# A change to a kernel

A Trainium2 kernel in raw Bass. Each change is traced through the code before it is run; then its result is given, and at the end why.

## The inputs

From the reference program:

~~~python
D_MODEL = 1024
BATCH = 1
SEQ = 256
DEPTH = 1
DEC_BATCH = 8
DEC_SEQ = 1
PAST_LEN = 256
PAGE_SIZE = 128
HEAD_DIM = 64
N_HEADS = D_MODEL // HEAD_DIM
ATTN_WIDTH = N_HEADS * HEAD_DIM
ROT_DIM = HEAD_DIM // 4
ROPE_THETA = 500000.0
MOBA_BLOCK = 256
MOBA_TOPK = 3
Q_CHUNK = 64
SSM_HEAD_DIM = 64
SSM_WIDTH = D_MODEL
SSM_HEADS = SSM_WIDTH // SSM_HEAD_DIM
SSM_GROUPS = 2
D_STATE = 128
CONV_W = 4
SSD_CHUNK = 128
CONV_DIM = SSM_WIDTH + 2 * SSM_GROUPS * D_STATE
MIX_WIDTH = ATTN_WIDTH + SSM_WIDTH
IN_COLS = 3 * ATTN_WIDTH + SSM_WIDTH + CONV_DIM + SSM_HEADS
PEER_HEADS = 8
PEER_NKEYS = 128
PEER_EXPERTS = PEER_NKEYS * PEER_NKEYS
PEER_QDIM = 256
PEER_TOPK = 16
PEER_CHUNK = 256
EPS = 1e-6
NEG_INF = -1e30
kernel_name = 'hybrid_moba_ssd_peer_step'
~~~

The reference program's inputs, by name, type and shape:

~~~text
x_prompt: float32 [1, 256, 1024]
x_sample: float32 [8, 1, 1024]
cache_k: float32 [1, 20, 128, 16, 64]
cache_v: float32 [1, 20, 128, 16, 64]
page_table: int32 [8, 2]
state_conv: float32 [1, 8, 3, 1536]
state_ssm: float32 [1, 8, 16, 64, 128]
g_mix: float32 [1, 1024]
w_in: float32 [1, 1024, 5648]
conv_w: float32 [1, 4, 1536]
conv_b: float32 [1, 1536]
dt_bias: float32 [1, 16]
a_log: float32 [1, 16]
d_skip: float32 [1, 16]
g_attn: float32 [1, 1024]
g_ssd: float32 [1, 1024]
w_out: float32 [1, 2048, 1024]
g_ffn: float32 [1, 1024]
peer_wq: float32 [1, 1024, 2048]
peer_keys: float32 [1, 8, 2, 128, 128]
peer_u: float32 [1, 16384, 1024]
peer_v: float32 [1, 16384, 1024]
g_final: float32 [1024]
~~~

## The kernel

This version passes the check below. Parts that the changes do not touch are left out, as marked.

~~~python
import math
from contextlib import ExitStack
import numpy as np
import concourse.bass as bass
from concourse import mybir
ALU = mybir.AluOpType
ACT = mybir.ActivationFunctionType
F32 = mybir.dt.float32
F32R = mybir.dt.float32r
BF16 = mybir.dt.bfloat16
U32 = mybir.dt.uint32
I32 = mybir.dt.int32
AX_X = mybir.AxisListType.X
P = 128
D = 1024
KD = D // P
TP = 256
NB = 8
NT = TP + NB
TT = TP // P
TILES = TT + 1
HD = 64
NH = 16
PAST = 256
PAGE = 128
NPG = PAST // PAGE
ROT = HD // 4
GROUPS = 2
# ... lines 29 to 31 left out
Q0, K0, V0 = (Z0 + KD * n for n in (1, 2, 3))
B0, C0 = X0 + KD, X0 + KD + GROUPS
PROJ = 4 * KD + CONV_CH
MIXC = 2 * KD
PH = 8
NKEY = 128
TOPK = 16
RING = 4
HS, NS = 4, 6
N_IN, N_OUT, N_Q = PROJ, KD * MIXC // KD, 2 * PH
EPS = 1e-6
SCALE = HD ** -0.5
# ... lines 44 to 49 left out
NPIECE = 2 * NKEY * D // PIECE
TG = 4
NTG = NT // TG
R0 = 60
# ... lines 54 to 60 stand in the diff
def constants():
    c = np.zeros((P, C_ALL), np.float32)
    c[:, C_ID:C_ID + P] = np.eye(P)
# ... lines 64 to 69 left out
    for h in (0, HD):
        for r in range(half):
            c[h + r, C_SWAP + h + half + r] = c[h + half + r, C_SWAP + h + r] = 1.0
            c[h + r, C_ROPC:C_ROPC + NT] = c[h + half + r, C_ROPC:C_ROPC + NT] = np.cos(ang[r])
            c[h + r, C_ROPS:C_ROPS + NT] = -np.sin(ang[r])
            c[h + half + r, C_ROPS:C_ROPS + NT] = np.sin(ang[r])
    i = np.arange(P)
    later = np.where(i[None, :] > i[:, None], np.float32(NEG), np.float32(0))
    c[:, C_AM:C_AM + P] = later
# ... lines 79 to 84 stand in the diff
            sel[2 * ch + p // HD, ch, p] = 1.0
    return c, sel
def build(nc, t):
    ctx = ExitStack()
    with ctx:
        def sb(name, shape, dt=F32, where=ctx):
            return where.enter_context(nc.sbuf_tensor(name, shape, dt))
        def ps(name, where, shape=(P, 512)):
            return where.enter_context(nc.psum_tensor(name, list(shape), F32))
        stage_sems = []
        def sem(name):
# ... lines 96 to 103 left out
        cst = sb("cst", [P, C_LAST])
# ... lines 105 to 109 left out
        ident = cst[:, C_ID:C_ID + P]
        ones = cst[:, C_ONE:C_ONE + P]
        iota = cst[:, C_IOTA:C_IOTA + P]
        ring_full = [lasting(f"ring_full{s}") for s in range(RING)]
        ring_used = [lasting(f"ring_used{s}") for s in range(RING)]
        def chain(eng, name):
            s, n = sem(name), [0]
            def link(*ins):
                for x in ins:
                    x.then_inc(s, 1)
                n[0] += len(ins)
                eng.wait_ge(s, n[0])
# ... lines 122 to 124 left out
            def link(*ins):
                for x in ins:
                    x.then_inc(s, 1)
                n[0] += len(ins)
                eng.wait_ge(s, base + n[0])
            return link
        def opened(eng, *sems):
            for s in sems:
                eng.sem_inc(s, 1)
        def load_ring(sp, i):
            for s in range(RING):
                sp.wait_ge(ring_used[s], i + 1)
                sp.dma_start(ring[:, s], t["w_ring"][i * RING + s].rearrange("p (a b) -> p a b", a=KD)
# ... lines 138 to 146 stand in the diff
        tail_s = sb("tail_s", [P, CONV_CH, NB, CONV_W - 1], where=st)
        tail_p = sb("tail_p", [P, CONV_CH, CONV_W - 1], where=st)
        acs = sb("acs", [NH, TP], where=st)
        tokh = sb("tokh", [P, TT, 3, NH], where=st)
        dd = sb("dd", [NH, 2, NB], where=st)
        xn = sb("xn", [P, KD, NT], where=st)
        rstd = sb("rstd", [P, 2, NT], where=st)
        wdt = sb("wdt", [P, KD, NH], where=st)
        hs = sb("hs", [P, HS, NB, P], where=st)
        bcb = sb("bcb", [P, 2, GROUPS, NB, P], where=st)
        room = sb("room", [P, NS * D], where=st)
        att = sb("att", [P, 2 * NT + TP + 6 * P + 6 * P], where=st)
# ... lines 159 to 180 stand in the diff
            n = math.prod(shape)
            names = "abcde"[:len(shape)]
            flat = flat[:, at:at + n]
            if len(shape) == 1:
                return flat
            return flat.rearrange(f"p ({' '.join(names)}) -> p {' '.join(names)}", **dict(zip(names[1:], shape[1:])))
        wide = bcb[:].rearrange("p a g b n -> p (a g b n)")
        sq, sel = part(wide, 0, KD, NT), part(wide[0:NH], KD * NT, KD, P)
        sq_att = part(wide, 0, KD, NT)
        sq_ssd = xn
        pages = part(room, 0, NS, D)
# ... lines 192 to 197 left out
        cs4 = part(room, spot + CONV_CH * NB * CONV_W, CONV_CH, NB, CONV_W)
        cvs = part(room, spot + 2 * CONV_CH * NB * CONV_W, CONV_CH, NB)
        dtw = part(att[0:NH], 0, 6, NT)
        tmp = part(att, 0, 2, NT)
        vtok = part(att, 2 * NT, TT, P)
# ... lines 203 to 216 stand in the diff
            outs[0] += n
            return eng.dma_start(dst, src).then_inc(out_done, 16)
        x_in = [sem(f"x_in{n}") for n in range(4)]
        (cst_in, par_in, wdt_in, cmx_in, sel_in, old_in, ptab_in) = map(sem, (
            "cst_in", "par_in", "wdt_in", "cmx_in", "sel_in", "old_in", "ptab_in"))
        squared, summed, var1, root1, normed, pj_copied = map(sem, ("squared", "summed", "var1", "root1", "normed", "pj_copied"))
        dt_ready, dt_a, dt_b, dt_c, dt_d, dec_in, dd_exp, te_in, te_out, acs_ready, tok_ready, tok_copied = map(sem, (
            "dt_ready", "dt_a", "dt_b", "dt_c", "dt_d", "dec_in", "dd_exp", "te_in", "te_out", "acs_ready", "tok_ready",
            "tok_copied"))
        conv_done, silu_done, convs_done, silus_done, cb_ready, cb_copied, dd_done, dds_done, xdt_done, ex_done, bc_done, bc_out = map(
            sem, ("conv_done", "silu_done", "convs_done", "silus_done", "cb_ready", "cb_copied", "dd_done", "dds_done",
                  "xdt_done", "ex_done", "bc_done", "bc_out"))
        hs_full = [sem(f"hs_full{s}") for s in range(HS)]
        hs_out = [sem(f"hs_out{s}") for s in range(HS)]
        decayed, fed, st_done, ys_done = map(sem, ("decayed", "fed", "st_done", "ys_done"))
        rows, x_turned, bcd, x_copied, xw_ready, d_ready, eb_ready, e_ready, w_ready, hb_ready, h0_copied, h1_done, y_ready, y_done = map(
            sem, ("rows", "x_turned", "bcd", "x_copied", "xw_ready", "d_ready", "eb_ready", "e_ready", "w_ready", "hb_ready",
                  "h0_copied", "h1_done", "y_ready", "y_done"))
        swapped, sw_free, qk_ready, s_ready, maxed, expd, p_ready, p_turned, pt_copied, o_ready, o_copied = map(sem, (
# ... lines 236 to 244 stand in the diff
             "sq_l", "sum_l", "var_l", "root_l", "mixed_l", "res_done", "sq8", "sum8", "var8", "root8"))
        N_SPREAD = 2 * GROUPS * NB * P // 512
        CT = [CONV_CH - 4 + n for n in range(4)] + list(range(KD))
        N_PAGES = 2 * NB * NPG
        with nc.Block() as block:
            @block.sync
            def _(sp):
                for n in range(4):
                    sp.dma_start(res[:, 2 * n:2 * n + 2], t["x"][:, 2 * n:2 * n + 2]).then_inc(x_in[n], 16)
                def tile(i):
                    s = i % RING
                    sp.wait_ge(ring_used[s], i // RING + 1)
                    sp.dma_start(ring[:, s], t["w_ring"][i].rearrange("p (a b) -> p a b", a=KD)).then_inc(ring_full[s], 16)
                def state(c):
                    s = c % HS
                    if c >= HS:
                        sp.wait_ge(hs_out[s], 16 * (c // HS))
                        sp.wait_ge(ys_done, c - HS + 1)
                    sp.dma_start(hs[:, s], t["state_ssm"][:, c]).then_inc(hs_full[s], 16)
                def state_out(c):
                    sp.wait_ge(st_done, c + 1)
                    sp.dma_start(t["ssm_s"][:, c], hs[:, c % HS]).then_inc(hs_out[c % HS], 16)
                def page(n):
                    if n >= NS:
                        sp.wait_ge(page_used, n - NS + 1)
# ... lines 270 to 272 left out
                    sp.dma_start(pages[:, n % NS], cache[bass.ds(at, 1)].rearrange("a p n -> p (a n)")
                                 ).then_inc(page_full[n % NS], 16)
                for i in range(CONV_CH):
                    tile(i)
                    if i == 3:
                        sp.dma_start(ptab[:], t["page_table"]).then_inc(ptab_in, 16)
                        sp.dma_start(sel, t["sel"]).then_inc(sel_in, 16)
                    if 4 <= i < 4 + HS:
                        state(i - 4)
                for c in range(KD):
# ... lines 283 to 292 left out
                    if c == 4:
# ... lines 294 to 297 left out
                        for n in range(NS):
                            page(n)
# ... lines 300 to 305 stand in the diff
                store(sp, t["k_out"], proj[:, K0:K0 + KD])
                sp.wait_ge(pj_copied, N_IN)
                store(sp, t["v_out"], proj[:, V0:V0 + KD])
# ... lines 309 to 312 left out
                for s in range(HS):
                    sp.wait_ge(hs_out[s], 16 * (KD // HS))
                sp.wait_ge(out_done, 16 * outs[0])
            @block.gpsimd
            def _(pool):
# ... lines 318 to 326 left out
                for c in range(KD):
                    s, g = c % HS, c * GROUPS // KD
                    pool.wait_ge(hs_full[s], 16 * (c // HS) + 16)
# ... lines 330 to 332 left out
                    pool.wait_ge(st_done, c)
                    nc.gpsimd.tensor_tensor(up[:], bcb[:, 0, g], xdt[:, c].unsqueeze(2).broadcast_to([P, NB, P]), ALU.mult
                                            ).then_inc(fed, 1)
# ... lines 336 to 341 stand in the diff
                pe.wait_ge(cst_in, 16)
                for k in range(KD):
                    pe.wait_ge(squared, k // 2 + 1)
                    mm = nc.tensor.matmul(hd[0][:, 0:NT], ones, sq[:, k], start=(k == 0), stop=(k == KD - 1))
# ... lines 346 to 351 left out
                def tile(i):
                    s = i % RING
                    pe.wait_ge(ring_full[s], 16 * (i // RING) + 16)
# ... lines 355 to 358 left out
                    mm.then_inc(ring_used[s], 1)
                def spread(n):
# ... lines 361 to 368 left out
                    nc.tensor.matmul(hd[n % 2][:], ones, part(room, 512 * n, 512), start=True, stop=True).then_inc(bc_done, 1)
                def scores(c):
                    if c == 0:
                        pe.wait_ge(bc_out, N_SPREAD)
                    else:
                        pe.wait_ge(o_copied, 2 * c)
# ... lines 375 to 463 left out
                for c in range(KD):
# ... lines 465 to 478 left out
                    tile(CONV_CH + 4 * c + 3)
                    mixed(c)
# ... lines 481 to 533 stand in the diff
                    for k in range(KD):
                        mm = nc.tensor.matmul(out_bank[d][:, 0:NT], ring[:, s, k], mix[:, half * KD + k],
# ... lines 536 to 552 stand in the diff
                    pe.wait_ge(sq8, k + 1)
                    return nc.tensor.matmul(pj[0][:, 0:NT], ones, xn[:, k], start=(k == 0), stop=(k == KD - 1))
                for d in range(6):
                    out_half(N_IN + 6 + d, d, 0, False, True)
                    if d >= 2:
# ... lines 558 to 564 stand in the diff
                    out_half(N_IN + 2 * d + 1, d, 0, False, True)
                    square_sum(d - 2)
# ... lines 567 to 570 left out
            def _(act):
                act.dma_start(cst[:], t["cst"][:, 0:C_LAST]).then_inc(cst_in, 16)
# ... lines 573 to 575 left out
                act.dma_start(cmx[:], t["cst"][:, C_LAST:C_ALL]).then_inc(cmx_in, 16)
                for n in range(4):
                    act.wait_ge(x_in[n], 16)
                    nc.scalar.activation(sq[:, 2 * n:2 * n + 2], res[:, 2 * n:2 * n + 2], ACT.Square).then_inc(squared, 1)
                act.wait_ge(var1, 1)
                nc.scalar.activation(rstd[:, 0], rstd[:, 0], ACT.Sqrt).then_inc(root1, 1)
                def copy(i):
                    at = CT[i] if i < CONV_CH else (Q0, K0, V0, Z0)[(i - CONV_CH) % 4] + (i - CONV_CH) // 4
                    act.wait_ge(ring_used[i % RING], i // RING + 2)
                    nc.scalar.copy(proj[:, at, :], pj[i % 2][:, 0:NT]).then_inc(pj_copied, 1)
# ... lines 586 to 589 left out
                def silu_samples(n):
                    act.wait_ge(convs_done, n + 1)
                    a, b = ((KD, CONV_CH), (0, KD))[n]
                    nc.scalar.activation(proj[:, a:b, TP:NT], cvs[:, a:b], ACT.Silu).then_inc(silus_done, 1)
                def spread_out(n):
                    act.wait_ge(bc_done, n + 1)
                    nc.scalar.copy(wide[:, 512 * n:512 * n + 512], hd[n % 2][:]).then_inc(bc_out, 1)
                def exps(c):
                    for j in range(2):
                        act.wait_ge(maxed, 2 * c + j + 1)
                        nc.scalar.activation(sc[:, j, 0:P], sc[:, j, 0:P], ACT.Exp, bias=stat[:, j, 0:1], scale=SCALE,
                                             accum_out=stat[:, j, 2:3])
                        nc.scalar.activation(sc[:, j, P:3 * P], sc[:, j, P:3 * P], ACT.Exp, bias=stat[:, j, 1:2],
                                             scale=SCALE, accum_out=stat[:, j, 3:4]).then_inc(expd, 1)
# ... lines 604 to 611 left out
                def probs_out(c):
                    for j in range(2):
                        act.wait_ge(p_turned, 2 * c + j + 1)
                        nc.scalar.copy(pt[:, j], hd[j][:, 0:3 * P]).then_inc(pt_copied, 1)
# ... lines 616 to 622 left out
                nc.scalar.activation(dtw[:, 2], dtw[:, 1], ACT.Exp, scale=-1.0).then_inc(dt_b, 1)
                nc.scalar.activation(par[0:NH, P_ALOG:P_ALOG + 1], par[0:NH, P_ALOG:P_ALOG + 1], ACT.Exp).then_inc(dt_b, 1)
# ... lines 625 to 629 left out
                nc.scalar.activation(dd[:, 0], dd[:, 0], ACT.Exp).then_inc(dd_exp, 1)
                act.wait_ge(te_in, TT)
                nc.scalar.activation(dtw[:, 1, 0:TP], dtw[:, 0, 0:TP], ACT.Exp).then_inc(te_out, 1)
# ... lines 633 to 651 left out
                for c in range(KD):
# ... lines 653 to 660 left out
                    if c:
                        probs_out(c - 1)
                    copy(CONV_CH + 4 * c + 2)
                    act.wait_ge(hb_ready, c + 1)
                    nc.scalar.copy(h0[:], xbp[:, TP:TP + P]).then_inc(h0_copied, 1)
# ... lines 666 to 690 stand in the diff
                for d in range(KD):
                    act.wait_ge(sum_s, 1)
                    act.wait_ge(res_done, d + 1)
                    nc.scalar.activation(xn[:, d], res[:, d], ACT.Square).then_inc(sq8, 1)
# ... lines 695 to 698 left out
            def _(dve):
                own = sem("c_own")
# ... lines 701 to 704 left out
                    return count[0]
                def link(*ins):
# ... lines 707 to 714 stand in the diff
                nc.vector.reciprocal(rstd[:, 0], rstd[:, 1]).then_inc(var1, 1)
                dve.wait_ge(root1, 1)
# ... lines 717 to 719 left out
                def conv(i):
# ... lines 721 to 731 left out
                    nc.vector.scalar_tensor_tensor(out=to[:, 3:TP], in0=proj[:, c, 0:TP - 3], scalar=cw[0],
                                                   in1=to[:, 3:TP], op0=ALU.mult, op1=ALU.add).then_inc(conv_done, 1)
                def conv_samples(n):
# ... lines 735 to 743 left out
                    nc.vector.tensor_tensor(cvs[:, a:b], cvs[:, a:b], par[:, P_CB + a:P_CB + b].unsqueeze(2).broadcast_to([P, b - a, NB]),
                                            ALU.add).then_inc(convs_done, 1)
# ... lines 746 to 751 left out
                nc.vector.tensor_scalar(u, e, 1.0, None, ALU.add).then_inc(dt_c, 1)
# ... lines 753 to 843 left out
                def sample_out(c):
# ... lines 845 to 849 left out
                    nc.vector.scalar_tensor_tensor(out=mix[:, c + KD, TP:NT], in0=proj[:, c + X0, TP:NT],
                                                   scalar=par[:, P_DSK + c:P_DSK + c + 1], in1=mix[:, c + KD, TP:NT],
                                                   op0=ALU.mult, op1=ALU.add).then_inc(ys_done, 1)
                def rope(c, n):
# ... lines 854 to 858 left out
                    nc.vector.tensor_tensor(tmp[:, 1], swb[:, 0:NT], rope_s, ALU.mult).then_inc(sw_free, 1)
                    dve.wait_ge(own, first)
                    dve.wait_ge(sw_free, 2 * c + n + 1)
                    nc.vector.tensor_tensor(proj[:, at, :], tmp[:, 0], tmp[:, 1], ALU.add).then_inc(qk_ready, 1)
                def masked(c):
# ... lines 864 to 867 left out
                    for j in range(2):
# ... lines 869 to 871 left out
                        nc.vector.tensor_scalar(stat[:, j, 0:2], stat[:, j, 0:2], -SCALE, None, ALU.mult).then_inc(maxed, 1)
                    for j in range(2):
                        nc.vector.tensor_copy(vtok[:, j], hd[j][:, 3 * P:4 * P])
                def normal(c):
                    for j in range(2):
                        dve.wait_ge(expd, 2 * c + j + 1)
                        link(nc.vector.reciprocal(stat[:, j, 4:6], stat[:, j, 2:4]))
                        nc.vector.tensor_scalar(sc[:, j, 0:P], sc[:, j, 0:P], stat[:, j, 4:5], None, ALU.mult)
                        nc.vector.tensor_scalar(sc[:, j, P:3 * P], sc[:, j, P:3 * P], stat[:, j, 5:6], None, ALU.mult
                                                ).then_inc(p_ready, 1)
                head_rows(0)
                for c in range(KD):
# ... lines 884 to 887 left out
                    if c == 0:
                        dve.wait_ge(silus_done, 2)
                        dve.wait_ge(dds_done, 1)
                        nc.vector.tensor_tensor(xdt[:], proj[:, X0:X0 + KD, TP:NT], dds[:, :, 1], ALU.mult).then_inc(xdt_done, 1)
                    rope(c, 0)
                    ssd_weights(c)
                    rope(c, 1)
                    ssd_state(c)
# ... lines 896 to 939 stand in the diff
                dve.wait_ge(root_s, 1)
                for k in range(KD):
                    nc.vector.scalar_tensor_tensor(out=mix[:, KD + k], in0=mix[:, KD + k], scalar=par[:, P_GSSD + k:P_GSSD + k + 1],
                                                   in1=rr[:, 1 + k * GROUPS // KD], op0=ALU.mult, op1=ALU.mult).then_inc(mixed_s, 1)
                dve.wait_ge(root_p, 1)
                for k in range(KD):
# ... lines 946 to 960 stand in the diff
                nc.vector.tensor_tensor(mix[:, 0:KD, TP:NT], tmp6, rr[:, 0, TP:NT].unsqueeze(1).broadcast_to([P, KD, NB]), ALU.mult
                                        ).then_inc(mixed_l, 1)
                for d in range(KD):
                    i = N_IN + 6 + d if d < 6 else N_IN + 2 * d + 1
                    dve.wait_ge(ring_used[i % RING], i // RING + 2)
                    nc.vector.tensor_tensor(res[:, d, :], res[:, d, :], out_bank[d][:, 0:NT], ALU.add).then_inc(res_done, 1)
                dve.wait_ge(sum8, 1)
                link(nc.vector.tensor_scalar(rr[:, 3], pj[0][:, 0:NT], 1.0 / D, EPS, ALU.mult, ALU.add))
                nc.vector.reciprocal(rr[:, 3], rr[:, 3]).then_inc(var8, 1)
# ... lines 970 to 974 left out
        with ExitStack() as s8:
# ... lines 976 to 1014 left out
            bank = [ps(f"bank{i}", s8) for i in range(8)]
# ... lines 1016 to 1018 left out
            (keys_in, cleared, xn_done, x_split, sm_moved, found_done, exp8, sub8, g_done, back, turned8,
             ig_done, key_laid) = map(sem, (
                 "keys_in", "cleared", "xn_done", "x_split", "sm_moved", "found_done", "exp8", "sub8",
                 "g_done", "back", "turned8", "ig_done", "key_laid"))
            q_copied = [sem(f"q_copied{i}") for i in range(RING)]
            sc_ready = [sem(f"sc_ready{i}") for i in range(2)]
            sc_copied = [sem(f"sc_copied{i}") for i in range(2)]
            raw_full = [sem(f"raw_full{i}") for i in range(RAW)]
            (hi_done, lo_done, used, gelu_done, g_b, g_mm, g_out, g_kept, row_done, wg_hi, wg_done, acc_done) = map(sem, (
# ... lines 1028 to 1031 left out
            with nc.Block() as block:
                @block.sync
                def _(sp):
                    sp.dma_start(keys, t["keys"]).then_inc(keys_in, 16)
                    with sp.Fori(base + 1, base + N_Q // RING) as i:
                        load_ring(sp, i)
                    for r in range(RAW):
                        sp.wait_ge(ring_used[r // 2], base + N_Q // RING + 1)
                        sp.dma_start(raw[:, r], t["uv"][r]).then_inc(raw_full[r], 16)
                    for b in range(2):
                        sp.wait_ge(sc_copied[b], 4 * N_Q // RING + 1)
# ... lines 1043 to 1059 left out
                            pool.wait_ge(hi_done, i * RAW + (r + 1))
                            nc.gpsimd.tensor_tensor(hl[:, r % HL, 1], raw[:, r], hl[:, r % HL, 0].bitcast(F32),
                                                    ALU.subtract).then_inc(lo_done, 1)
# ... lines 1063 to 1069 stand in the diff
                            if kind == "q":
                                pe.wait_ge(ring_full[s], 16 * i + 16 * (base + 1))
                                pe.wait_ge(q_copied[s], i + 1)
                                for k in range(KD):
                                    mm = nc.tensor.matmul(qb[s][:, 0:NT], ring[:, s, k], xn[:, k], start=(k == 0), stop=(k == KD - 1))
# ... lines 1075 to 1080 stand in the diff
                                    n = min(P, NT - k * P)
                                    mm = nc.tensor.matmul(scb[b][0:n, k * P:(k + 1) * P], qst[:, s, k * P:k * P + n],
                                                          keys[:, i * RING + s, :], start=True, stop=True)
                                mm.then_inc(sc_ready[b], 1)
                    def up(turn, j, wait=True):
# ... lines 1086 to 1119 left out
                    for j in range(4):
                        up(0, j, wait=j > 1)
# ... lines 1122 to 1211 left out
                def _(dve):
# ... lines 1213 to 1318 left out
                    def add(g, ds):
# ... lines 1320 to 1368 left out
def kernel(**inputs):
# ... lines 1370 to 1382 left out
    cst, sel = constants()
    par = np.zeros((P, P_ALL), np.float32)
    for at, v in ((P_GMIX, col(x["g_mix"][0])), (P_CB, col(x["conv_b"][0])), (P_DSK, col(np.repeat(x["d_skip"][0], HD))),
                  (P_GAT, col(x["g_attn"][0])), (P_GSSD, col(x["g_ssd"][0])), (P_GFFN, col(x["g_ffn"][0])),
                  (P_GFIN, col(x["g_final"])),
                  (P_CW, x["conv_w"][0].T.reshape(CONV_CH, P, CONV_W).transpose(1, 0, 2).reshape(P, -1))):
# ... lines 1389 to 1429 left out
~~~

## The check

Each version is built for the chip and then run in the instruction-level simulator with its race detector on. The run must end, and the outputs must be finite and agree with the reference within bounds. A version can fail by a data race, a semaphore race, a deadlock, NaN or inf, wrong values, a read of memory that it has not written, or a refusal by the build. The simulator fills memory that was never written with NaN and refuses most reads of bytes that still belong to an earlier tile. The race detector takes semaphore waits and drains, with what follows from them, as order. Queue order serves between TensorE's matmuls and transposes, except in the row-tile case below; on another engine it does not order a compute instruction's write after an earlier compute instruction's read, whatever the distance. It also counts as data races, when nothing orders them, two engines on one PSUM bank and 32-partition quadrant, reads included; two matmuls from different row tiles of one tiling mode into one bank and quadrant; and two Pool instructions in which different Q7 cores both read or both write the same 16 partitions, the cores being counted from each operand's start partition. A wait on an engine's compute instruction covers its earlier compute instructions. Most reads of SBUF or PSUM bytes last written under another tensor's name are refused, padding included.

## Change 1, to the kernel above

~~~diff
--- before.py
+++ after.py
@@ -54,7 +54,9 @@
 BR, BW = 5, 130
 C_ID, C_ONE, C_IOTA, C_LAST, C_ROPC, C_ROPS, C_AM, C_CM = np.cumsum([0, P, P, P, P, NT, NT, 3 * P]).tolist()
 C_SWAP = C_LAST
-C_ALL = C_CM + P
+C_HM = C_CM + P
+C_SB = C_HM + NH
+C_ALL = C_SB + NB
 (P_GMIX, P_CW, P_CB, P_DSK, P_GAT, P_GSSD, P_GFFN, P_GFIN, P_DTB, P_ALOG) = np.cumsum(
     [0, KD, CONV_CH * CONV_W, CONV_CH, KD, KD, KD, KD, KD, 1]).tolist()
 P_ALL = P_ALOG + 1
@@ -79,6 +81,8 @@
     c[:, C_AM + 2 * P:C_AM + 3 * P] = later
     c[:, C_CM:C_CM + P] = i[None, :] >= i[:, None]
     c[:, C_IOTA:C_IOTA + P] = i[None, :]
+    c[:, C_HM:C_HM + NH] = i[:, None] % NH == np.arange(NH)[None, :]
+    c[:, C_SB:C_SB + NB] = i[:, None] // NH == np.arange(NB)[None, :]
     sel = np.zeros((NH, KD, P), np.float32)
     for ch in range(KD):
         for p in range(P):
@@ -138,9 +142,9 @@
                              ).then_inc(ring_full[s], 16)
         st = ctx.enter_context(ExitStack())
         cmx = sb("cmx", [P, C_ALL - C_LAST], where=st)
-        swap, rope_c, rope_s, amask, cmask = (
+        swap, rope_c, rope_s, amask, cmask, head_of, row_of = (
             cmx[:, at - C_LAST:at - C_LAST + n]
-            for at, n in ((C_SWAP, P), (C_ROPC, NT), (C_ROPS, NT), (C_AM, 3 * P), (C_CM, P)))
+            for at, n in ((C_SWAP, P), (C_ROPC, NT), (C_ROPS, NT), (C_AM, 3 * P), (C_CM, P), (C_HM, NH), (C_SB, NB)))
         mix = sb("mix", [P, MIXC, NT], where=st)
         proj = sb("proj", [P, PROJ, NT], where=st)
         dth = sb("dth", [NH, NT], where=st)
@@ -159,22 +163,15 @@
         u5 = sb("u5", [P, NB, P], where=st)
         up = sb("up", [P, NB, P], where=st)
         stat = sb("astat", [P, 2, 6], where=st)
-        cb = sb("cb", [P, TT, GROUPS, P], where=st)
-        btok = sb("btok", [P, TT, GROUPS, P], where=st)
-        xtok = sb("xtok", [P, TT, P], where=st)
+        ssd = sb("ssd", [P, 2 * TT * GROUPS * P + 4 * TP + 8 * P], where=st)
         row = sb("row", [NH, 2, TP], where=st)
-        dec = sb("dec", [P, 2, TP], where=st)
-        wgt = sb("wgt", [P, 2, TP], where=st)
-        eb = sb("eb", [P, 2, P], where=st)
-        cs = sb("cs", [P, 2, P], where=st)
-        xw = sb("xw", [P, TT, P], where=st)
         h0 = sb("h0", [P, P], where=st)
         h1 = sb("h1", [P, KD, P], where=st)
         dds = sb("dds", [P, KD, 2, NB], where=st)
         xdt = sb("xdt", [P, KD, NB], where=st)
-        qbd = sb("qbd", [P, NB, KD, 2], where=st)
-        pr = sb("pr", [P, NB, KD, 2], where=st)
-        a6 = sb("a6", [P, 4], where=st)
+        pick = sb("pick", [P, KD, NH], where=st)
+        qk6 = sb("qk6", [P, KD, NB], where=st)
+        s6 = sb("s6", [NH, 6, NB], where=st)
         o6 = sb("o6", [P, KD, NB], where=st)
         ptab = sb("ptab", [1, NB * NPG], I32, where=st)
         def part(flat, at, *shape):
@@ -203,14 +200,21 @@
         sc = part(att, 2 * NT + TP, 2, 3 * P)
         pt = part(att, 2 * NT + TP + 6 * P, 2, 3 * P)
         rr = part(att, 2 * NT + TP, 4, NT)
-        flat5 = u5[:].rearrange("p b n -> p (b n)")
-        st6, p6, dg = flat5[:, 0:PAST], flat5[:, PAST:2 * PAST + 1], flat5[:, 2 * PAST + 1:2 * PAST + 1 + P]
-        pts = part(up[:].rearrange("p b n -> p (b n)"), 0, NPG + 1, P)
-        tmp6 = up[:].rearrange("p b n -> p (b n)")[:, 4 * P:4 * P + KD * NB].rearrange("p (c b) -> p c b", c=KD)
+        cb, btok = part(ssd, 0, TT, GROUPS, P), part(ssd, 4 * P, TT, GROUPS, P)
+        dec, wgt, xtok = part(ssd, 8 * P, 2, TP), part(ssd, 12 * P, 2, TP), part(ssd, 16 * P, TT, P)
+        eb, cs, xw = part(ssd, 18 * P, 2, P), part(ssd, 20 * P, 2, P), part(ssd, 22 * P, TT, P)
+        p6 = part(ssd[0:NH], 0, NB, PAST)
+        flat5, flatp, flath = (x[:].rearrange(f"p {n} -> p ({n})") for x, n in ((u5, "b n"), (up, "b n"), (hs, "s b n")))
+        sel6 = part(flat5[0:NH], 0, KD, P)
+        q6 = part(flatp, 0, NB, KD * NH)
+        pad6 = part(flath, 0, NPG, NB, P)
+        pad6_rows = [flath[:, g * NB * P:g * NB * P + NB * (P + NH)].rearrange("p (b y) -> p b y", b=NB)[:, :, 0:NH] for g in range(NPG)]
+        v6 = part(flath, 2 * NB * P, D)
+        tmp6 = part(flath, 3 * NB * P, KD, NB)
         pj = [ps(f"pj{i}", st) for i in range(2)]
         hd = [ps(f"hd{i}", st) for i in range(2)]
         swb, bcp, xbp, yb = ps("swb", st), ps("bcp", st), ps("xbp", st), ps("yb", st)
-        out_bank = [pj[0], pj[1], hd[1], xbp, yb, swb, bcp, hd[0]]
+        out_bank = [pj[0], pj[1], yb, swb, xbp, bcp, hd[1], hd[0]]
         out_done = lasting("out_done")
         outs = [0]
         def store(eng, dst, src, n=1):
@@ -236,9 +240,10 @@
             "swapped", "sw_free", "qk_ready", "s_ready", "maxed", "expd", "p_ready", "p_turned", "pt_copied", "o_ready",
             "o_copied"))
         page_full = [sem(f"page_full{s}") for s in range(NS)]
-        (page_used, zeroed, q_spread, st_copied, ss_ready, max6, exp6, p6_ready, pt6_ready, pts_ready, own_ready, att_s) = map(sem, (
-            "page_used", "zeroed", "q_spread", "st_copied", "ss_ready", "max6", "exp6", "p6_ready", "pt6_ready", "pts_ready",
-            "own_ready", "att_s"))
+        (page_used, picked, zeroed, q_spread, own_ready, own_copied, max6, exp6, p6_ready, sel6_in, pt6_ready, pts_ready,
+         v6_ready, v6_masked, o6_ready, att_s) = map(sem, (
+             "page_used", "picked", "zeroed", "q_spread", "own_ready", "own_copied", "max6", "exp6", "p6_ready", "sel6_in",
+             "pt6_ready", "pts_ready", "v6_ready", "v6_masked", "o6_ready", "att_s"))
         (z_done, gated, sq_s, sum_s, var_s, root_s, mixed_s, sq_p, sum_p, var_p, root_p, mixed_p, sq_l, sum_l, var_l, root_l,
          mixed_l, res_done, sq8, sum8, var8, root8) = map(sem, (
              "z_done", "gated", "sq_s", "sum_s", "var_s", "root_s", "mixed_s", "sq_p", "sum_p", "var_p", "root_p", "mixed_p",
@@ -300,6 +305,8 @@
                 for i in range(N_IN, N_IN + RING):
                     tile(i)
                 state_out(KD - 1)
+                sp.wait_ge(ys_done, KD)
+                sp.dma_start(sel6, t["sel"]).then_inc(sel6_in, 16)
                 for n in range(NS, N_PAGES):
                     page(n)
                 sp.wait_ge(qk_ready, 2 * KD)
@@ -336,6 +343,12 @@
                     pool.wait_ge(decayed, c + 1)
                     pool.wait_ge(fed, c + 1)
                     nc.gpsimd.tensor_tensor(hs[:, s], hs[:, s], up[:], ALU.add).then_inc(st_done, 1)
+                pool.wait_ge(st_done, KD)
+                nc.gpsimd.memset(flatp, 0.0).then_inc(zeroed, 1)
+                for s in range(2):
+                    pool.wait_ge(hs_out[s], 16 * (KD // HS))
+                pool.wait_ge(ys_done, KD - 2)
+                nc.gpsimd.memset(flath[:, 0:2 * NB * P], 0.0).then_inc(zeroed, 1)
             @block.tensor
             def _(pe):
                 opened(pe, *ring_used)
@@ -481,53 +494,58 @@
                     scores(c)
                 def key_pages(first, end):
                     for b in range(first, end):
+                        n = b * NPG
+                        if b >= 2:
+                            pe.wait_ge(exp6, b - 1)
                         for g in range(NPG):
-                            n = b * NPG + g
-                            pe.wait_ge(page_full[n % NS], 16 * (n // NS) + 16)
-                            for c in range(KD):
-                                at = g * P + b * NH + 2 * c
-                                mm = nc.tensor.matmul(swb[:, at:at + 2], pages[:, n % NS, c * P:(c + 1) * P], qbd[:, b, c, :],
-                                                      start=True, stop=True)
-                            mm.then_inc(page_used, 1)
-                pe.wait_ge(q_spread, 4)
+                            pe.wait_ge(page_full[(n + g) % NS], 16 * ((n + g) // NS) + 16)
+                        for c in range(KD):
+                            mm = nc.tensor.matmul((swb, yb)[b % 2][0:NH, 0:PAST], q6[:, b, c * NH:(c + 1) * NH],
+                                                  pages[:, n % NS:n % NS + NPG, c * P:(c + 1) * P], start=(c == 0), stop=(c == KD - 1))
+                        mm.then_inc(page_used, NPG)
+                pe.wait_ge(q_spread, 3)
+                pe.wait_ge(picked, 2)
+                pe.wait_ge(eb_ready, KD)
+                for c in range(KD):
+                    mm = nc.tensor.matmul(bcp[0:NH, 0:NB], pick[:, c], qk6[:, c], start=(c == 0), stop=(c == KD - 1))
+                mm.then_inc(own_ready, 1)
                 pe.wait_ge(sw_free, 2 * KD)
-                key_pages(0, 2)
+                key_pages(0, 1)
+                pe.wait_ge(y_done, KD)
+                key_pages(1, 2)
                 turn_probs(KD - 1)
                 key_pages(2, 4)
                 attend(KD - 1)
                 key_pages(4, NB)
                 pe.wait_ge(sq_s, 1)
+                pe.wait_ge(own_copied, 1)
                 for n, bank in enumerate((bcp, xbp)):
                     for k in range(4):
                         mm = nc.tensor.matmul(bank[:, 0:NT], ones, sq_ssd[:, 4 * n + k], start=(k == 0), stop=(k == 3))
                 mm.then_inc(sum_s, 1)
-                pe.wait_ge(st_copied, 1)
-                pe.wait_ge(y_done, KD)
-                for g in range(NPG):
-                    nc.tensor.transpose(yb[:, g * P:(g + 1) * P], st6[:, g * P:(g + 1) * P], ident)
-                nc.tensor.matmul(yb[:, PAST:PAST + 1], pr[:].rearrange("p b c j -> p (b c j)"), ones[:, 0:1],
-                                 start=True, stop=True).then_inc(ss_ready, 1)
                 pe.wait_ge(sq_p, 1)
                 for k in range(KD):
                     mm = nc.tensor.matmul(hd[0][:, 0:TP], ones, sq_att[:, k, 0:TP], start=(k == 0), stop=(k == KD - 1))
                 mm.then_inc(sum_p, 1)
-                pe.wait_ge(p6_ready, 1)
-                for g in range(NPG):
-                    nc.tensor.transpose(swb[:, g * P:(g + 1) * P], p6[:, g * P:(g + 1) * P], ident)
-                nc.tensor.matmul(swb[:, PAST:PAST + P], ones, dg, start=True, stop=True).then_inc(pt6_ready, 1)
+                for b in range(NB):
+                    pe.wait_ge(p6_ready, b + 1)
+                    for g in range(NPG):
+                        nc.tensor.transpose(hd[1][:, (g * NB + b) * NH:(g * NB + b + 1) * NH], p6[:, b, g * P:(g + 1) * P],
+                                            cst[0:NH, C_ID:C_ID + NH])
+                pe.wait_ge(sel6_in, 16)
+                for c in range(KD):
+                    mm = nc.tensor.matmul(hd[1][:, PAST + c * NB:PAST + (c + 1) * NB], sel6[:, c], s6[:, 5], start=True, stop=True)
+                mm.then_inc(pt6_ready, 1)
                 pe.wait_ge(var_s, 1)
-                pe.wait_ge(pts_ready, 1)
+                pe.wait_ge(pts_ready, 2)
                 for b in range(NB):
                     for g in range(NPG):
                         n = (NB + b) * NPG + g
                         pe.wait_ge(page_full[n % NS], 16 * (n // NS) + 16)
-                    for c in range(KD):
-                        at = b * NH + 2 * c
-                        for g in range(NPG):
-                            n = (NB + b) * NPG + g
-                            mm = nc.tensor.matmul(bcp[:, at:at + 2], pages[:, n % NS, c * P:(c + 1) * P], pts[:, g, at:at + 2],
-                                                  start=(g == 0), stop=(g == NPG - 1))
-                    mm.then_inc(page_used, NPG)
+                        for m, bank in enumerate((bcp, xbp)):
+                            mm = nc.tensor.matmul(bank[:], pad6[:, g, b], pages[:, n % NS, m * 4 * P:(m + 1) * 4 * P],
+                                                  start=(b == 0 and g == 0), stop=(b == NB - 1 and g == NPG - 1))
+                        mm.then_inc(page_used, 1)
                 def out_half(i, d, half, start, stop):
                     s = i % RING
                     pe.wait_ge(ring_full[s], 16 * (i // RING) + 16)
@@ -536,17 +554,27 @@
                                               start=(start and k == 0), stop=(stop and k == KD - 1))
                     mm.then_inc(ring_used[s], 1)
                     return mm
+                def values():
+                    pe.wait_ge(v6_masked, 2)
+                    pe.wait_ge(o6_ready, 1)
+                    for c in range(KD):
+                        mm = nc.tensor.matmul(hd[1][:, c * NB:(c + 1) * NB], v6[:, c * P:(c + 1) * P], row_of, start=True, stop=True)
+                    mm.then_inc(v6_ready, 1)
+                def late_sums():
+                    pe.wait_ge(var_p, 1)
+                    pe.wait_ge(sq_l, 1)
+                    for k in range(KD):
+                        mm = nc.tensor.matmul(hd[0][:, 0:NB], ones, sq_att[:, k, TP:NT], start=(k == 0), stop=(k == KD - 1))
+                    mm.then_inc(sum_l, 1)
                 pe.wait_ge(pj_copied, N_IN)
-                pe.wait_ge(o_copied, 2 * KD)
-                pe.wait_ge(exp6, 1)
+                pe.wait_ge(exp6, NB)
                 for d in range(6):
                     pe.wait_ge(mixed_s, KD)
+                    if d == 4:
+                        late_sums()
                     out_half(N_IN + d, d, 1, True, False)
-                pe.wait_ge(var_p, 1)
-                pe.wait_ge(sq_l, 1)
-                for k in range(KD):
-                    mm = nc.tensor.matmul(hd[0][:, 0:NB], ones, sq_att[:, k, TP:NT], start=(k == 0), stop=(k == KD - 1))
-                mm.then_inc(sum_l, 1)
+                    if d == 0:
+                        values()
                 pe.wait_ge(mixed_p, KD)
                 pe.wait_ge(mixed_l, 1)
                 def square_sum(k):
@@ -558,7 +586,7 @@
                         square_sum(d - 2)
                 for d in range(6, KD):
                     if d == 6:
-                        pe.wait_ge(att_s, 2)
+                        pe.wait_ge(att_s, 1)
                     else:
                         pe.wait_ge(var_l, 1)
                     out_half(N_IN + 2 * d, d, 1, True, False)
@@ -666,25 +694,34 @@
                     if c:
                         attended(c - 1)
                     copy(CONV_CH + 4 * c + 3)
+                def sample_exps(b):
+                    act.wait_ge(max6, b + 1)
+                    nc.scalar.activation(p6[:, b], (swb, yb)[b % 2][0:NH, 0:PAST], ACT.Exp, bias=s6[:, 2, b:b + 1], scale=SCALE,
+                                         accum_out=s6[:, 3, b:b + 1])
+                    nc.scalar.activation(s6[:, 4, b:b + 1], s6[:, 0, b:b + 1], ACT.Exp, bias=s6[:, 2, b:b + 1], scale=SCALE
+                                         ).then_inc(exp6, 1)
                 exps(KD - 1)
+                sample_exps(0)
+                probs_out(KD - 1)
                 act.wait_ge(pj_copied, N_IN)
                 nc.scalar.activation(proj[:, Z0:Z0 + KD], proj[:, Z0:Z0 + KD], ACT.Silu).then_inc(z_done, 1)
-                probs_out(KD - 1)
-                act.wait_ge(gated, 1)
-                act.wait_ge(ring_used[(N_IN - 1) % RING], (N_IN - 1) // RING + 2)
-                nc.scalar.activation(sq_ssd[:], mix[:, KD:MIXC], ACT.Square).then_inc(sq_s, 1)
+                sample_exps(1)
+                sample_exps(2)
                 attended(KD - 1)
                 act.wait_ge(o_copied, 2 * KD)
                 act.wait_ge(ys_done, KD)
                 nc.scalar.activation(sq_att[:, :, 0:TP], mix[:, 0:KD, 0:TP], ACT.Square).then_inc(sq_p, 1)
-                act.wait_ge(max6, 1)
-                nc.scalar.activation(p6, yb[:, 0:PAST + 1], ACT.Exp, bias=a6[:, 1:2], scale=SCALE,
-                                     accum_out=a6[:, 2:3]).then_inc(exp6, 1)
+                sample_exps(3)
+                act.wait_ge(gated, 1)
+                act.wait_ge(ring_used[(N_IN - 1) % RING], (N_IN - 1) // RING + 2)
+                nc.scalar.activation(sq_ssd[:], mix[:, KD:MIXC], ACT.Square).then_inc(sq_s, 1)
+                for b in range(4, NB):
+                    sample_exps(b)
                 act.wait_ge(var_s, 1)
                 nc.scalar.activation(rr[:, 1:3], rr[:, 1:3], ACT.Sqrt).then_inc(root_s, 1)
                 act.wait_ge(var_p, 1)
                 nc.scalar.activation(rr[:, 0, 0:TP], rr[:, 0, 0:TP], ACT.Sqrt).then_inc(root_p, 1)
-                act.wait_ge(att_s, 2)
+                act.wait_ge(att_s, 1)
                 nc.scalar.activation(sq_att[:, :, TP:NT], mix[:, 0:KD, TP:NT], ACT.Square).then_inc(sq_l, 1)
                 act.wait_ge(var_l, 1)
                 nc.scalar.activation(rr[:, 0, TP:NT], rr[:, 0, TP:NT], ACT.Sqrt).then_inc(root_l, 1)
@@ -707,8 +744,9 @@
                     for x in ins:
                         n = mark(x)
                     dve.wait_ge(own, n)
-                nc.vector.memset(qbd[:], 0.0).then_inc(zeroed, 1)
-                nc.vector.memset(pr[:], 0.0).then_inc(zeroed, 1)
+                link(nc.vector.memset(pick[:], 0.0))
+                for j in range(2):
+                    nc.vector.memset(pick[j * HD:(j + 1) * HD].rearrange("p c h -> p (c h)")[:, j::NH + 2], 1.0).then_inc(picked, 1)
                 dve.wait_ge(par_in, 16)
                 dve.wait_ge(summed, 1)
                 link(nc.vector.tensor_scalar(rstd[:, 1], hd[0][:, 0:NT], 1.0 / D, EPS, ALU.mult, ALU.add))
@@ -896,44 +934,57 @@
                     if c < KD - 1:
                         head_rows(c + 1)
                     else:
-                        dve.wait_ge(zeroed, 2)
+                        dve.wait_ge(zeroed, 1)
                         dve.wait_ge(qk_ready, 2 * KD)
                         for j in range(2):
                             r = slice(j * HD, (j + 1) * HD)
-                            qs, ks = (proj[r, n:n + KD, TP:NT].rearrange("p c b -> p b c") for n in (Q0, K0))
-                            nc.vector.tensor_copy(qbd[r, :, :, j], qs).then_inc(q_spread, 1)
-                            nc.vector.tensor_tensor(pr[r, :, :, j], qs, ks, ALU.mult).then_inc(q_spread, 1)
+                            nc.vector.tensor_copy(q6[r, :, j::NH + 2], proj[r, Q0:Q0 + KD, TP:NT].rearrange("p c b -> p b c")
+                                                  ).then_inc(q_spread, 1)
+                        nc.vector.tensor_tensor(qk6[:], proj[:, Q0:Q0 + KD, TP:NT], proj[:, K0:K0 + KD, TP:NT], ALU.mult
+                                                ).then_inc(q_spread, 1)
                     ssd_out(c)
                     masked(c)
+                def sample_max(b):
+                    dve.wait_ge(page_used, NPG * (b + 1))
+                    link(nc.vector.tensor_reduce(s6[:, 1, b:b + 1], (swb, yb)[b % 2][0:NH, 0:PAST], AX_X, ALU.max))
+                    link(nc.vector.tensor_tensor(s6[:, 1, b:b + 1], s6[:, 1, b:b + 1], s6[:, 0, b:b + 1], ALU.max))
+                    nc.vector.tensor_scalar(s6[:, 2, b:b + 1], s6[:, 1, b:b + 1], -SCALE, None, ALU.mult).then_inc(max6, 1)
+                def sample_probs(b):
+                    dve.wait_ge(exp6, b + 1)
+                    link(nc.vector.tensor_tensor(s6[:, 3, b:b + 1], s6[:, 3, b:b + 1], s6[:, 4, b:b + 1], ALU.add))
+                    link(nc.vector.reciprocal(s6[:, 3, b:b + 1], s6[:, 3, b:b + 1]))
+                    nc.vector.tensor_scalar(p6[:, b], p6[:, b], s6[:, 3, b:b + 1], None, ALU.mult)
+                    nc.vector.tensor_scalar(s6[:, 5, b:b + 1], s6[:, 4, b:b + 1], s6[:, 3, b:b + 1], None, ALU.mult).then_inc(p6_ready, 1)
+                dve.wait_ge(own_ready, 1)
+                nc.vector.tensor_copy(s6[:, 0], bcp[0:NH, 0:NB]).then_inc(own_copied, 1)
+                dve.wait_ge(own_copied, 1)
+                sample_max(0)
+                normal(KD - 1)
+                sample_max(1)
+                sample_probs(0)
                 sample_out(KD - 1)
+                sample_max(2)
+                sample_probs(1)
                 dve.wait_ge(z_done, 1)
                 dve.wait_ge(y_done, KD)
                 dve.wait_ge(ys_done, KD)
                 nc.vector.tensor_tensor(mix[:, KD:MIXC], mix[:, KD:MIXC], proj[:, Z0:Z0 + KD], ALU.mult).then_inc(gated, 1)
-                normal(KD - 1)
-                dve.wait_ge(page_used, NB * NPG)
-                nc.vector.tensor_copy(st6, swb[:, 0:NPG * P]).then_inc(st_copied, 1)
+                for b in range(3, NB):
+                    sample_max(b)
+                    sample_probs(b - 1)
+                sample_probs(NB - 1)
                 dve.wait_ge(sum_s, 1)
                 dve.wait_ge(pt_copied, 2 * KD)
                 dve.wait_ge(o_ready, 2 * KD)
                 link(*[nc.vector.tensor_scalar(rr[:, 1 + n], (bcp, xbp)[n][:, 0:NT], GROUPS / D, EPS, ALU.mult, ALU.add)
                        for n in range(2)])
-                dve.wait_ge(ss_ready, 1)
-                link(nc.vector.tensor_reduce(a6[:, 0:1], yb[:, 0:PAST + 1], AX_X, ALU.max))
-                nc.vector.tensor_scalar(a6[:, 1:2], a6[:, 0:1], -SCALE, None, ALU.mult).then_inc(max6, 1)
+                dve.wait_ge(pt6_ready, 1)
+                dve.wait_ge(zeroed, 2)
+                for g in range(NPG):
+                    nc.vector.tensor_copy(pad6_rows[g], hd[1][:, g * P:(g + 1) * P].rearrange("p (b h) -> p b h", b=NB)).then_inc(pts_ready, 1)
+                nc.vector.tensor_tensor(o6[:], proj[:, V0:V0 + KD, TP:NT], hd[1][:, PAST:PAST + KD * NB].rearrange("p (c b) -> p c b", c=KD),
+                                        ALU.mult).then_inc(o6_ready, 1)
                 nc.vector.reciprocal(rr[:, 1:3], rr[:, 1:3]).then_inc(var_s, 1)
-                dve.wait_ge(exp6, 1)
-                link(nc.vector.reciprocal(a6[:, 3:4], a6[:, 2:3]))
-                link(nc.vector.tensor_scalar(p6, p6, a6[:, 3:4], None, ALU.mult))
-                nc.vector.tensor_scalar(dg, ident, p6[:, PAST:PAST + 1], None, ALU.mult).then_inc(p6_ready, 1)
-                dve.wait_ge(pt6_ready, 1)
-                dve.wait_ge(st_done, KD)
-                nc.vector.tensor_copy(pts.rearrange("p g n -> p (g n)"), swb[:, 0:PAST + P]).then_inc(pts_ready, 1)
-                dve.wait_ge(pts_ready, 1)
-                for j in range(2):
-                    r = slice(j * HD, (j + 1) * HD)
-                    mine = pts[r, NPG].rearrange("p (b c j) -> p j c b", b=NB, j=2)[:, j]
-                    nc.vector.tensor_tensor(o6[r], proj[r, V0:V0 + KD, TP:NT], mine, ALU.mult).then_inc(own_ready, 1)
                 dve.wait_ge(sum_p, 1)
                 link(nc.vector.tensor_scalar(rr[:, 0, 0:TP], hd[0][:, 0:TP], 1.0 / D, EPS, ALU.mult, ALU.add))
                 nc.vector.reciprocal(rr[:, 0, 0:TP], rr[:, 0, 0:TP]).then_inc(var_p, 1)
@@ -946,15 +997,19 @@
                     nc.vector.scalar_tensor_tensor(out=mix[:, k, 0:TP], in0=mix[:, k, 0:TP], scalar=par[:, P_GAT + k:P_GAT + k + 1],
                                                    in1=rr[:, 0, 0:TP], op0=ALU.mult, op1=ALU.mult).then_inc(mixed_p, 1)
                 dve.wait_ge(page_used, N_PAGES)
-                dve.wait_ge(own_ready, 2)
-                for j in range(2):
-                    r = slice(j * HD, (j + 1) * HD)
-                    past = bcp[r, 0:P].rearrange("p (b c j) -> p j c b", b=NB, j=2)[:, j]
-                    nc.vector.tensor_tensor(mix[r, 0:KD, TP:NT], past, o6[r], ALU.add).then_inc(att_s, 1)
+                dve.wait_ge(hs_out[2], 16 * (KD // HS))
+                for m, bank in enumerate((bcp, xbp)):
+                    nc.vector.tensor_tensor(part(v6, m * 4 * P, NH // 2, HD), part(bank, 0, NH // 2, HD),
+                                            head_of[:, m * NH // 2:(m + 1) * NH // 2].unsqueeze(2).broadcast_to([P, NH // 2, HD]),
+                                            ALU.mult).then_inc(v6_masked, 1)
+                dve.wait_ge(v6_ready, 1)
+                dve.wait_ge(o6_ready, 1)
+                nc.vector.tensor_tensor(mix[:, 0:KD, TP:NT], part(hd[1], 0, KD, NB), o6[:], ALU.add).then_inc(att_s, 1)
                 dve.wait_ge(sum_l, 1)
                 link(nc.vector.tensor_scalar(rr[:, 0, TP:NT], hd[0][:, 0:NB], 1.0 / D, EPS, ALU.mult, ALU.add))
                 nc.vector.reciprocal(rr[:, 0, TP:NT], rr[:, 0, TP:NT]).then_inc(var_l, 1)
-                dve.wait_ge(att_s, 2)
+                dve.wait_ge(att_s, 1)
+                dve.wait_ge(hs_out[3], 16 * (KD // HS))
                 link(nc.vector.tensor_tensor(tmp6, mix[:, 0:KD, TP:NT], par[:, P_GAT:P_GAT + KD].unsqueeze(2).broadcast_to([P, KD, NB]),
                                              ALU.mult))
                 dve.wait_ge(root_l, 1)
@@ -1063,7 +1118,6 @@
                 @block.tensor
                 def _(pe):
                     opened(pe, *sc_ready)
-                    pe.wait_ge(keys_in, 16)
                     pe.wait_ge(xn_done, KD)
                     for i in range(N_Q // RING):
                         for kind, s in order:
@@ -1075,6 +1129,7 @@
                                 mm.then_inc(ring_used[s], 1)
                             else:
                                 b = s % 2
+                                pe.wait_ge(keys_in, 16)
                                 pe.wait_ge(q_copied[s], i + 2)
                                 pe.wait_ge(sc_copied[b], i * 4 + (2 * (s // 2) + 1))
                                 for k in range(TILES):
~~~

### Trace

1. Hunks in order.
- Constants: adds `C_HM` (NH columns) and `C_SB` (NB columns), filled with `i % NH == h` and `i // NH == b`. `cmx` grows by 24 words.
- Buffers: eight SSD tensors merge into `ssd`. `qbd`, `pr` and `a6` go; `pick`, `qk6` and `s6` come.
- Views: `p6` on `ssd`, `sel6` on `u5`, `q6` on `up`, and `pad6`, `v6`, `tmp6` on `hs`. `out_bank` is reordered.
- Semaphores: `st_copied` and `ss_ready` go; `picked`, `own_copied`, `sel6_in`, `v6_ready`, `v6_masked`, `o6_ready` come.
- SP loads `sel6`. Pool clears `flatp` and `flath[:, 0:2048]`.
- PE: scores go per sample to `swb`/`yb`, own score to `bcp`, transposes to `hd[1]`, padded values to `bcp`/`xbp`, then `values()` and `late_sums()`.
- ACT: `sample_exps`. DVE: `sample_max`, `sample_probs`, masking.
- Second block: `keys_in` moves to the score branch.

2. Sizes. The `ssd` parts sit at 0, 4P, 8P, 12P, 16P, 18P, 20P and 22P, ending at 24P = 8P + 8P + 8P. No two overlap. Removed words are 128+128+4 = 260. Added are 128+64+48 = 240, plus 24 in `cmx`. Growth is about 16 bytes, and left-out lines prevent a full total.

3. Does `q6` index correctly? `j::NH + 2` over 128 columns gives j, 18+j, ..., 126+j, eight entries, equal to c*16 + 2c + j. Chunk c therefore feeds only heads 2c and 2c+1, from partition half j. `pick` uses the same stride; its 1.0 writes follow a `link` on the clear. Stationary `[128,16]` and moving `[128,2,128]` give `[16,256]`, matching the element count of `[0:NH, 0:PAST]`. The page slot `n % NS` is 0, 2 or 4, so the pair never wraps.

4. Is `up` free for the clear? Pool waits `st_done, KD`, after its last add reading `up`. DVE waits `zeroed, 1` before writing `q6`. The second clear covers `hs` slots 0 and 1, last used by c=4 and 5: `hs_out` at 32 covers the stores and `ys_done, 6` covers sample reads. Pool's second increment is queued behind its first, and the rows are written only after `zeroed, 2`.

5. Could DVE at c=7 hang on `zeroed, 1`? It needs all eight Pool states. State 7 needs `ys_done` 4, reached before c=7. The exact SP and Pool lines issuing the decay and load are left out; the printed ones show no dependency on DVE's later work.

6. Own score. PE writes `bcp[0:16, 0:8]` after `q_spread, 3`, which covers earlier DVE reads, and after `eb_ready, KD`. The line reading `bcp` for `eb` is not printed. DVE copies it and PE waits `own_copied, 1` before the group sums reuse `bcp`.

7. First trips. `key_pages(0,1)` writes `swb` after `sw_free, 16` and sets `page_used` to 2. `sample_max(0)` meets 2, then `max6` = 1 and ACT gives `exp6` = 1. Sample 1 uses `yb` after `y_done, 8`, giving `page_used` 4. Sample 2 rewrites `swb` only after `exp6, 1`, which follows both the DVE and ACT reads. The two readers of one bank are ordered by `max6`.

8. Is there a cycle through the new SP wait `ys_done, KD`? Pages 0 to 5 are loaded earlier. DVE needs only samples 0 and 1 (pages 0 to 3) before `sample_out(KD - 1)`, so SP can proceed to page 6. Sample 3 needs pages 6, 7 and `exp6` 2, which ACT gives before `attended(KD - 1)`. `sample_exps(2)` needs `max6` 3: pages 4, 5 and `sample_out(7)`, both free. `attend(7)` follows sample 3 on PE. `sample_exps(3)` needs `sample_max(3)`, issued after `gated`, whose `z_done` was issued earlier. For b=7 PE needs `exp6` 6, DVE `page_used` 16, ACT `max6` 8. Each is supplied by a predecessor.

9. May ACT overwrite `ssd` through `p6`? `p6` uses columns 0 to 2047: `cb`, `btok`, `dec`, `wgt`. `max6` follows DVE's `own_ready`, and PE issued that after the whole channel loop. The Trainium skill's TensorE page has matmuls completing in program order, so loop reads are finished. `eb`, `cs` and `xw` lie outside.

10. `hd[1]` lost the `o_copied` wait. Is it still protected? ACT waits `o_copied, 2 * KD` before issuing `sq_p`, and PE waits `sq_p, 1` before the transposes. Transposes occupy (g*8+b)*16, up to 255; the own probabilities occupy 256 to 319. The `[16,128]` input pairs with a 16-by-16 identity. `sel6` waits for its DMA; that DMA waits for the last `u5` use through `ys_done, 8`.

11. Padded rows: stride 144 puts sample b at b*128 + 16b. The last is 1008 to 1023 within g; g=1 slices to 2176, inside 4096 columns. Unwritten entries are Pool zeros. The stationary `pad6[:, g, b]` yields row b*16+h, and other rows add zero. `start` occurs once per bank at b=0, g=0 and `stop` at the last pair. 512 fp32 columns equal one bank, as the PSUM page of the skill permits. PE waited `var_s`, so the sums in `bcp`/`xbp` were read.

12. Masking multiplies one PSUM input by SBUF `head_of`, legal for VectorE. Its output `v6` is `hs` slot 2, with `hs_out[2]` at 32 and DVE's earlier `ys_done, KD` wait. `values()` sums rows with `i // NH == b`, giving `[channel, sample]`. It waits `v6_masked, 2` and `o6_ready, 1`; the latter follows all DVE reads of `hd[1]`. `tmp6` in slot 3 has `hs_out[3]`.

13. Output banks. `yb`/`swb` at d=2,3 follow `exp6, 8`; `xbp`/`bcp` at d=4,5 follow `v6_masked, 2`; `hd[1]` waits `att_s, 1`, now one increment; `hd[0]` waits `var_l`. `late_sums()` before d=4 needs `sq_l`, hence `att_s`, hence `v6_ready` issued after d=0: no cycle. PE's first four output tiles were loaded before the remaining pages.

14. Softmax: past and own share the maximum, the denominator is `s6` row 3 plus row 4, and row 5 is the normalised own weight. `exp6` is on ACT's second instruction and covers the accumulator output.

15. `keys_in` now precedes the first score matmul in every score branch; the query branch does not read `keys`.

16. Weighing: no printed line yields a fault. The riskiest accesses are `hd[1]` reuse, closed by `pe.wait_ge(sq_p, 1)`, and the `hs` overlay, closed by the `hs_out` and `ys_done` waits. Remaining doubt is the unseen SSD and state lines and the builder's treatment of a 3-D moving operand with a 2-D output. The forecast is a pass.

Verdict before the run: it passes the check (chance of passing: 82 in 100).

### Result

The version passed the check. It also gave the right result on a Trainium2 chip.

## Why change 1 passed

A near version failed with a data race:

~~~text
RaceCondition: Single-core race (core 0)
WRITE(room) without proper synchronization with prior op READ(room) which is PE instruction #673, but this WRITE is only synchronized with PE instructions through #666. The current op is SDMA packets on HWDGE queue of SP (qSPDynamicHW) engines 0,1,2,3,4,5,6,7,8,9,10,11,12,13,14,15 (#83 on engine 0).
Prior Instruction I-1754 :  PE Matmult wait:S[page_full5]>=16 out=[dt.float32@swb_set:[[512, 16], [1, 256]]] in=[dt.float32@room_set+4096:[[6144, 128], [1024, 2], [1, 128]], dt.float32@up_set+256:[[1024, 128], [1, 16]]] start_tensor_calc=True stop_tensor_calc=False tile_size=(128, 32) tile_position=(0, 0) 
[cut]
~~~

From that version to this one:

~~~diff
--- before.py
+++ after.py
@@ -241,7 +241,7 @@
             "o_copied"))
         page_full = [sem(f"page_full{s}") for s in range(NS)]
-        (page_used, picked, zeroed, q_spread, own_ready, own_copied, s6_ready, max6, exp6, p6_ready, sel6_in, pt6_ready, pts_ready,
+        (page_used, picked, zeroed, q_spread, own_ready, own_copied, max6, exp6, p6_ready, sel6_in, pt6_ready, pts_ready,
          v6_ready, v6_masked, o6_ready, att_s) = map(sem, (
-             "page_used", "picked", "zeroed", "q_spread", "own_ready", "own_copied", "s6_ready", "max6", "exp6", "p6_ready", "sel6_in",
+             "page_used", "picked", "zeroed", "q_spread", "own_ready", "own_copied", "max6", "exp6", "p6_ready", "sel6_in",
              "pt6_ready", "pts_ready", "v6_ready", "v6_masked", "o6_ready", "att_s"))
         (z_done, gated, sq_s, sum_s, var_s, root_s, mixed_s, sq_p, sum_p, var_p, root_p, mixed_p, sq_l, sum_l, var_l, root_l,
@@ -503,6 +503,5 @@
                             mm = nc.tensor.matmul((swb, yb)[b % 2][0:NH, 0:PAST], q6[:, b, c * NH:(c + 1) * NH],
                                                   pages[:, n % NS:n % NS + NPG, c * P:(c + 1) * P], start=(c == 0), stop=(c == KD - 1))
-                        mm.then_inc(s6_ready, 1)
-                        pe.sem_inc(page_used, NPG)
+                        mm.then_inc(page_used, NPG)
                 pe.wait_ge(q_spread, 3)
                 pe.wait_ge(picked, 2)
@@ -947,5 +946,5 @@
                     masked(c)
                 def sample_max(b):
-                    dve.wait_ge(s6_ready, b + 1)
+                    dve.wait_ge(page_used, NPG * (b + 1))
                     link(nc.vector.tensor_reduce(s6[:, 1, b:b + 1], (swb, yb)[b % 2][0:NH, 0:PAST], AX_X, ALU.max))
                     link(nc.vector.tensor_tensor(s6[:, 1, b:b + 1], s6[:, 1, b:b + 1], s6[:, 0, b:b + 1], ALU.max))
~~~

Page-slot reuse is where the near version broke. SP refills slot `n % NS` after `sp.wait_ge(page_used, n - NS + 1)`. In `key_pages` the passing version puts `.then_inc(page_used, NPG)` on the c = 7 matmul, the last reader of that sample's two pages. Its increment fires on completion and covers the seven matmuls before it. Sample 2 raises `page_used` to 6; pages 10 and 11, which reuse slots 4 and 5, wait for 5 and 6.

The near version attached the completion to `s6_ready` and raised `page_used` with `pe.sem_inc(page_used, NPG)`. The PSUM page of the Trainium skill says that a sequencer instruction waits only for earlier ones to be dispatched, so the count can arrive while a matmul still reads. The message fits: the named read starts at `room` element 4096, slot 4, with `up` offset 256, sample 2, c = 0. The SP write was ordered only through PE #666, while the read is #673.

DVE now waits `page_used, NPG * (b + 1)`, which stays a completion signal for the score bank. The simulator passed, and the chip gave the right result.

The trace in hindsight. Steps 7 and 8 come nearest to deciding the case: they count `page_used` to 2, 4 and 16 and find no cycle. Neither asks whether the increment means completion, nor whether SP may overwrite `room` once it arrives, and step 16 names `hd[1]` and `hs` as the riskiest instead. So the slot-reuse risk stayed unexamined. Steps 5 and 6 rest partly on left-out lines, as does the closing doubt on the SSD and state lines. The pass settles those for the simulator's check, along with the builder's acceptance of the 3-D moving operand beside a 2-D output.

To carry over. When a TensorE semaphore count frees a DMA buffer for refill, check that the increment sits on the last matmul reading the buffer or on a later one, and not on a separate sequencer increment after it with no wait on that matmul and no drain between.
